# A change to a kernel

A Trainium2 kernel in raw Bass. Each change is traced through the code before it is run; then its result is given, and at the end why.

## The inputs

From the reference program:

~~~python
D_MODEL = 1024
BATCH = 1
SEQ = 512
DEPTH = 1
GRID_W = 64
CTX_LEN = 256
D_MIX = D_MODEL
GLA_WIDTH = D_MIX // 2
POOL_WIDTH = D_MIX - GLA_WIDTH
GLA_HEADS = 4
GLA_DV = GLA_WIDTH // GLA_HEADS
GLA_DK = GLA_DV // 2
GLA_QK = GLA_HEADS * GLA_DK
GATE_RANK = 16
GATE_NORMALIZER = 16.0
GLA_CHUNK = 64
POOL_GROUPS = 4
POOL_GC = POOL_WIDTH // POOL_GROUPS
POOL_WINDOWS = (2, 4, 8, 16)
N_EXPERTS = 32
TOP_K = 4
D_FF = D_MODEL
SWIGLU_LIMIT = 7.0
SWIGLU_ALPHA = 1.702
EXPERT_BLOCK = 128
N_MOD = 6
EPS = 1e-6
D_IN = 2 * GLA_QK + 2 * GLA_WIDTH + 2 * GATE_RANK + POOL_WIDTH
SPLIT_POINTS = (GLA_QK, 2 * GLA_QK, 2 * GLA_QK + GLA_WIDTH, 2 * GLA_QK + 2 * GLA_WIDTH,
                2 * GLA_QK + 2 * GLA_WIDTH + GATE_RANK, 2 * GLA_QK + 2 * GLA_WIDTH + 2 * GATE_RANK)
DEPTH_2 = 2
PLE_DIM = 256
ROPE_THETA = 10000.0
NORM_EPS = 1e-6
Q_BLOCK = 128
RET_WIDTH = D_MODEL // 2
RET_HEADS = 8
RET_HEAD_DIM = RET_WIDTH // RET_HEADS
RET_CHUNK = 128
S5_GROUP = 16
S5_STATE = 64
def setup_inputs(seed=0):
    out = dict(first_inputs(seed))
    for name, value in second_inputs(seed + 1).items():
        if name != "x":
            out[name + "_2"] = value
    return out
def setup_inputs(seed=0):
    import zlib
    import numpy as np
    out = dict(_drawn_inputs(seed))
    spreads = {}
    factors = {'gla_norm_w': 4.098, 'b_gu': 5.493, 'b_down': 6.488, 'diff_lambda_q1_2': 6.033}
    for name, (base, spread) in spreads.items():
        noise = np.random.default_rng([zlib.crc32(name.encode()), seed]).standard_normal(out[name].shape)
        drawn = base * np.exp(spread * noise) if base else spread * noise
        out[name] = __import__('jax').numpy.asarray(drawn.astype(out[name].dtype))
    for name, factor in factors.items():
        out[name] = (out[name] * factor).astype(out[name].dtype)
    return out
~~~

## The kernel

This version passes the check below. Parts that the changes do not touch are left out, as marked.

~~~python
import numpy as np
import concourse.bass as bass
from concourse import mybir
F32 = mybir.dt.float32
F32R = mybir.dt.float32r
BF16 = mybir.dt.bfloat16
I32 = mybir.dt.int32
U32 = mybir.dt.uint32
ALU = mybir.AluOpType
ACT = mybir.ActivationFunctionType
AX = mybir.AxisListType
EPS = 1e-6
# ... lines 13 to 67 left out
        lo = w // 2
# ... lines 69 to 84 left out
    at, out = 0, {}
# ... lines 86 to 101 left out
class Side:
    def __init__(self, e, sem, at, frees):
        self.e, self.sem, self.at, self.frees = e, sem, at, frees
        self.n, self.seen, self.jobs, self.slow = 0, {}, [], []
        self.u, self.limit, self.squares, self.loop, self.pair = 0, None, 2, None, False
    def wait_ge(self, sem, value):
        if value > self.seen.get(sem, 0):
            self.seen[sem] = value
            if self.loop is None:
                self.e.wait_ge(sem, value)
            else:
                j, per, after = self.loop
                self.e.wait_ge(sem, j * per.get(sem, 0) + value)
                self.e.sem_inc(after, 1)
# ... lines 116 to 125 left out
        self.at[key if isinstance(key, tuple) else (key,)] = self.n
    def own(self):
        self.wait_ge(self.sem, self.n)
    def free(self, name):
        if not self.at.known:
            self.frees.setdefault(name, []).append((self.sem, self.n))
# ... lines 132 to 137 left out
    def step(self):
        if not self.advance(self.jobs) or self.pair:
            self.advance(self.slow)
    def finish_jobs(self):
        while self.jobs:
            self.step()
# ... lines 144 to 146 left out
class Vector(Side):
    def tt(self, o, x, y, op, key=None):
        self.own()
        self.inc(self.e.tensor_tensor(o, x, y, op), key)
    def ts(self, o, x, s1, s2, op0, op1, key=None):
        self.own()
        if op1 is None:
            self.inc(self.e.tensor_scalar(o, x, s1, None, op0), key)
        else:
            self.inc(self.e.tensor_scalar(o, x, s1, s2, op0, op1), key)
    def stt(self, o, x, s, y, op0, op1, key=None):
        self.own()
        self.inc(self.e.scalar_tensor_tensor(out=o, in0=x, scalar=s, in1=y, op0=op0, op1=op1), key)
    def copy(self, o, x, key=None):
        self.own()
        self.inc(self.e.tensor_copy(o, x), key)
    def recip(self, o, x, key=None):
        self.own()
        self.inc(self.e.reciprocal(o, x), key)
# ... lines 166 to 175 left out
    def act(self, o, x, f, key=None, bias=None, scale=None, accum=None):
        kw = {}
        if bias is not None:
            kw["bias"] = bias
        if scale is not None:
            kw["scale"] = scale
        if accum is not None:
            kw["accum_out"] = accum
        self.own()
        self.inc(self.e.activation(o, x, f, **kw), key)
    def copy(self, o, x, key=None):
        self.act(o, x, ACT.Copy, key)
class Tensor(Side):
    def __init__(self, e, sem, at, frees, banks, ident):
        Side.__init__(self, e, sem, at, frees)
        self.banks, self.ident = banks, ident
        self.turn, self.inuse, self.cur, self.prev = 0, [], {}, {}
    def turns(self, sem, at, loop):
        x = Tensor(self.e, sem, at, self.frees, self.banks, self.ident)
        x.loop = loop
        return x
    def bank(self, name, held=(), at=None):
        b = at
        while b is None:
            b = self.turn % 8
            self.turn += 1
            if b in held or b in self.inuse:
                b = None
        self.banks[name] = b
        self.prev[name] = self.cur.get(b)
        self.cur[b] = name
        return b
    def claim(self, name):
        for sem, value in self.frees.get(self.prev[name], ()):
            self.wait_ge(sem, value)
    def mm(self, o, l_, r_, start, stop, key=None, count=False):
        ins = self.e.matmul(o, l_, r_, start=start, stop=stop, skip_group_check=True)
        if count or key is not None:
            self.inc(ins, key)
# ... lines 215 to 220 left out
        self.e.matmul(o, x, self.ident, start=start, stop=False, is_transpose=True, skip_group_check=True)
    def tp(self, o, x, key=None, count=False):
        k = x.shape[0]
        ins = self.e.transpose(o, x, self.ident[0:k, 0:k])
        if count or key is not None:
            self.inc(ins, key)
# ... lines 227 to 232 left out
        self.before = slot[3]
# ... lines 234 to 257 left out
def build(nc, ins, out):
    TOFF, _ = table_offsets()
    I = ins
# ... lines 261 to 263 left out
    KC = sb("KC", [128, 256])
# ... lines 265 to 274 left out
    PS = nc.alloc_psum_tensor("ps", [128, 4096], F32)
    PB = [PS[:, i * 512:(i + 1) * 512] for i in range(8)]
    hm_d = nc.dram_tensor("hm_scratch", (512, 1024), F32).ap()
    y_d = nc.dram_tensor("y_scratch", (NBLK * 128, 1024), F32).ap()
    ident = KC[:, 0:128]
    ones = KC[:, 128:256]
# ... lines 281 to 294 left out
    def pe(*key):
        return s_pe, at_pe[key]
    def dve(*key):
        return s_dve, at_dve[key]
    def act(*key):
        return s_act, at_act[key]
    def pool(*key):
        return s_pool, at_pool[key]
    def loaded(name):
        return s_ld.get(name), n_ld.get(name, 0)
# ... lines 305 to 310 left out
    def a(lo, n, shape=None):
        v = ar[:, lo:lo + n]
        return v if shape is None else v.rearrange("p (a b) -> p a b", b=shape)
    def r(lo, n, shape=None):
        v = arr[:, lo:lo + n]
        return v if shape is None else v.rearrange("p (a b) -> p a b", b=shape)
    def place(at, n, split=False):
# ... lines 318 to 322 left out
    def bank_of(name):
        return PB[banks[name]] if name in banks else PB[0]
# ... lines 325 to 328 left out
    def barrier_of(q, key):
        for table, s_ in ((at_pe, s_pe), (at_dve, s_dve), (at_act, s_act)):
            q.wait_ge(s_, table["all", key])
# ... lines 332 to 348 left out
        m, o, lo = u.kt * u.n, (u.i % NUNIT) * UNIT, u.w.base + u.k0 * u.n
# ... lines 350 to 364 left out
            q.inc(q.e.tensor_tensor(lo, raw, h.bitcast(F32), ALU.subtract), (st.tag, "lo", i))
# ... lines 366 to 368 left out
        h, _, lo = unit_tiles(u)
# ... lines 370 to 377 left out
        st.lo = lambda i: dve(tag, "lo", i)
# ... lines 379 to 381 left out
    def plan_cols(st, w, kt, lo, n, split=True):
# ... lines 383 to 394 left out
    for lo, n in ((0, 512), (1536, 128), (512, 512), (1024, 512), (1568, 512)):
# ... lines 396 to 444 left out
    X = main_stream("x", [x for x in OLD if x not in LENT])
# ... lines 446 to 504 left out
    def dense_pe(p, st, name, widths, x_of, kt, mode="fm", ntile=4, n=512, after=None, between=None):
        for c, width in enumerate(widths):
            nt = (width // 128) if mode == "fm" else ntile
            bs = [p.bank((name, c, m)) for m in range(nt)]
            p.inuse.extend(bs)
            k0 = 0
            while k0 < kt:
                u, h, l_ = take_unit(p, st)
                last = k0 + u.kt == kt
                for m in range(nt):
                    key = (name, c, m)
                    o = PB[bs[m]]
                    if m == 0:
                        p.wait_ge(*st.lo(u.i))
                    if k0 == 0:
                        p.claim(key)
                    for k in range(u.kt):
                        kk = k0 + k
                        end = k == u.kt - 1
                        stop = last and end
                        if mode == "fm":
                            xh, xl, tok = x_of(kk)
                            if tok is not None:
                                p.wait_ge(*tok)
                            ms = slice(m * 128, (m + 1) * 128)
                            p.mm3(o[:, 0:n], (h[:, k, ms], l_[:, k, ms]), (xh, xl), kk == 0, stop,
                                  key if stop else None, end)
                        else:
                            xh, xl, tok = x_of(kk, m)
                            if tok is not None:
                                p.wait_ge(*tok)
                            p.mm3(o[:, 0:width], (xh, xl), (h[:, k, :], l_[:, k, :]), kk == 0, stop,
                                  key if stop else None, end)
                    if last and after is not None:
                        after(c, m)
                i = k0 // (UNIT // width)
                k0 += u.kt
                p.note((st.tag, "used", u.i))
                if between is not None and c == 0:
                    between(i)
                if not last:
                    p.step()
            for b in bs:
                p.inuse.remove(b)
            p.step()
# ... lines 550 to 614 left out
        for name, at, n, half, src in R1:
            load(q, "rows", rows[at:at + n, half * 128:half * 128 + 128], src)
    def load_pe(p):
        p.wait_ge(*loaded("kc"))
        p.wait_ge(*loaded("x"))
# ... lines 620 to 624 left out
        p.wait_ge(*loaded("ctx"))
# ... lines 626 to 631 left out
        p.wait_ge(*loaded("rows"))
# ... lines 633 to 663 left out
    def sumsq_pe(p, tag, nk, T, sq, mat=None, held=()):
        b = p.bank(("sumsq", tag), held)
        for k in range(nk):
            p.wait_ge(*act("square", tag, k))
# ... lines 668 to 670 left out
    def root1_dve(v, tag, nk, T, r_, scale):
        v.wait_ge(*pe("sumsq", tag, nk - 1))
        v.ts(r_, bank_of(("sumsq", tag))[:, 0:T], scale, EPS, ALU.mult, ALU.add, ("var", tag))
        v.free(("sumsq", tag))
    def root2_act(q, tag, r_):
        q.wait_ge(*dve("var", tag))
        q.act(r_, r_, ACT.Sqrt, ("root", tag))
    def root3_dve(v, tag, r_):
        v.wait_ge(*act("root", tag))
# ... lines 680 to 752 left out
    def mod_pe(p):
        sumsq_pe(p, "x", 8, 512, sq1)
        sumsq_pe(p, "ctx", 8, 256, sq1)
        turn = []
        for c in FIRST:
# ... lines 758 to 763 left out
            turn = [part]
# ... lines 765 to 790 left out
    def hn_low(v, s, k):
        v.wait_ge(*act("hn high", s, k))
# ... lines 793 to 833 left out
        for lo, n, xh, xl in ((0, 512, HXh, HXl), (512, 256, HCh, HCl)):
# ... lines 835 to 883 left out
        for lo, n in ((0, 512), (512, 256)):
# ... lines 885 to 935 left out
    def pw(lo, n, shape=None):
# ... lines 937 to 977 left out
        for lo, dst, nm in ((0, B0, "s5_b_re_2"), (64, B0, "s5_b_im_2"), (64, BI, "s5_b_re_2"), (0, BI, "s5_b_im_2")):
            load(g, "s5b", dst[lo:lo + 64, :, :], I[nm][0].rearrange("g p c -> p g c"))
        for lo, nm in ((0, "s5_c_re_2"), (64, "s5_c_im_2")):
# ... lines 981 to 988 left out
    def s5_pool(g):
        g.wait_ge(*loaded("s5b"))
# ... lines 991 to 1005 left out
        for s_ in range(8):
# ... lines 1007 to 1032 left out
        for s_ in s_kst:
            g.wait_ge(s_, 8 * 16)
        g.wait_ge(*loaded("zero"))
# ... lines 1036 to 1097 left out
    def s5_small_act(q):
        q.wait_ge(*loaded("s5p"))
# ... lines 1100 to 1120 left out
    def s5_small_pe(p):
        b = p.bank("s5 l")
        p.wait_ge(*loaded("s5p"))
# ... lines 1124 to 1131 left out
        p.wait_ge(*loaded("s5c"))
# ... lines 1133 to 1137 left out
        p.wait_ge(*loaded("s5jm"))
# ... lines 1139 to 1170 left out
    def s5_large_dve(v):
        v.wait_ge(*loaded("s5b16"))
# ... lines 1173 to 1214 left out
    def gates_pe(p):
        p.wait_ge(*loaded("wgk"))
# ... lines 1217 to 1227 left out
    def gates_dve(v):
# ... lines 1229 to 1236 left out
        v.wait_ge(*loaded("scan"))
# ... lines 1238 to 1252 left out
    def gates_act(q):
        yield
        for h in range(2):
            q.wait_ge(*dve("gk", 2 * h + 1, 512))
            if h:
                q.wait_ge(*dve("gate sums", 1))
# ... lines 1259 to 1294 left out
        q.act(KM, QM, ACT.Exp, scale=-1.0 / 16)
        q.act(QM, QM, ACT.Exp, scale=1.0 / 16)
        q.act(QBs[ci % 2], BC[:, cb, 0:512], ACT.Exp, ("e all", ci), scale=1.0 / 16)
    def decay_products(v, ci):
        ht = ci // 2
# ... lines 1300 to 1305 left out
    def gla_pe(p):
        for ht in range(2):
            OB = [p.bank(("o", ht, hl)) for hl in range(2)]
            p.inuse.extend(OB)
            for d in range(2):
# ... lines 1311 to 1321 left out
                for hl in range(2):
# ... lines 1323 to 1325 left out
                    for j in range(4):
                        js = slice(j * 128, (j + 1) * 128)
# ... lines 1328 to 1330 left out
                for hl in range(2):
# ... lines 1332 to 1334 left out
                    for j in range(4):
                        js = slice(j * 128, (j + 1) * 128)
# ... lines 1337 to 1376 left out
    def head_norm_act(q, ht):
        for hl in range(2):
            q.wait_ge(*pe("o", 2 * ht + 1, hl))
            q.wait_ge(*pe("poolw", 3))
            if ht:
                q.wait_ge(*pe("sumsq", ("head", 0, hl), 0))
# ... lines 1383 to 1405 left out
        for ht in range(2):
# ... lines 1407 to 1430 left out
    def gla_dve(v):
        for ht in range(2):
            for d in range(2):
# ... lines 1434 to 1441 left out
                v.wait_ge(*loaded("mask"))
# ... lines 1443 to 1492 left out
    def tile_pe(p, k):
# ... lines 1494 to 1499 left out
        if k == 0:
            p.claim("ssq")
            p.claim("logits")
            p.wait_ge(*loaded("router"))
# ... lines 1504 to 1513 left out
    def shift_pe(p):
        bs = [p.bank(("shift", c)) for c in range(3)]
        p.wait_ge(*loaded("router"))
# ... lines 1517 to 1519 left out
        p.wait_ge(*dve("shift parts"))
# ... lines 1521 to 1553 left out
        def f(c, m):
            kk = c * 4 + m
            v.wait_ge(*pe(name, c, m))
            b = bank_of((name, c, m))[:, :]
            if gcol is None:
                v.tt(hk(kk), b, hk(kk), ALU.add, ("resid", tag, kk))
            else:
                v.stt(hk(kk), b, gcol(kk), hk(kk), ALU.mult, ALU.add, ("resid", tag, kk))
            v.free((name, c, m))
            if tag is not None:
                v.jobs.append(tile_dve(v, kk))
# ... lines 1565 to 1567 left out
    def parts(lo, nk):
# ... lines 1569 to 1572 left out
    def split_dve(v, tag, hl, src, ks=range(8)):
        for k in ks:
            v.wait_ge(*act("high", tag, k))
            v.tt(hl[1][:, k, :], src(k), hl[0][:, k, :].bitcast(F32), ALU.subtract, ("parts", tag, k))
    def of_parts(tag, hl):
        return lambda k: (hl[0][:, k, :], hl[1][:, k, :], dve("parts", tag, k))
# ... lines 1579 to 1581 left out
    def biases_pool(g):
# ... lines 1583 to 1593 left out
        g.wait_ge(*loaded("bias"))
# ... lines 1595 to 1649 left out
        add = resid(v, "out", lambda k: M(2, k), "mlp")
# ... lines 1651 to 1663 left out
    def router_dve(v):
# ... lines 1665 to 1668 left out
        v.wait_ge(*act("root mlp"))
        v.recip(rt, rs, "rms mlp")
        v.wait_ge(*act("root parts"))
        v.tt(R3[:, :, 2], rs.rearrange("p (t x) -> p t x", x=2)[:, :, 0], R3[:, :, 0], ALU.subtract, "root parts")
    def router_act(q):
        q.finish_all()
        q.wait_ge(*dve("var"))
        q.act(rs, rt, ACT.Sqrt, "root mlp")
        q.act(R3[:, :, 0:2].bitcast(F32R), rs.rearrange("p (t x) -> p t x", x=2), ACT.Copy, ("root parts",))
        q.wait_ge(*pe("root row"))
        q.copy(rrow, bank_of("root row")[0:3, :], "root row")
        q.free("root row")
        q.wait_ge(*dve("rms mlp"))
        for t in range(4):
            for h in range(2):
# ... lines 1684 to 1686 left out
                q.act(xs[t % 2][:, h * 512:(h + 1) * 512], bank_of(("hmt", t, h))[:, :], ACT.Copy,
                      scale=rt[:, 2 * t:2 * t + 1])
# ... lines 1689 to 1693 left out
    def router_pe(p):
# ... lines 1695 to 1698 left out
        p.wait_ge(*dve("root parts"))
# ... lines 1700 to 1702 left out
    def rows_out_pe(p, t):
        for h in range(2):
# ... lines 1705 to 1709 left out
            p.wait_ge(*act("root row"))
# ... lines 1711 to 1744 left out
    def route_dve(v):
# ... lines 1746 to 1758 left out
        for name in ("tri", "iota", "tok", "pmod", "sel"):
            v.wait_ge(*loaded("t_" + name))
# ... lines 1761 to 1765 left out
        sums = bank_of("ranks")[:, 128:256].rearrange("p (t e) -> p t e", e=32)
# ... lines 1767 to 1855 left out
    def halves_dve(v, z, name, hi, lo):
        v.wait_ge(*z.act("high", *name))
# ... lines 1858 to 1860 left out
        p.bank(name, at=0)
        p.claim(name)
        p.bank(name, at=1)
# ... lines 1864 to 1892 left out
    def gu_pe(p, z, e, i, what, lhs, after=None):
# ... lines 1894 to 1995 left out
    def gather_rows(g, i, idx, s_):
        g.e.indirect_dma_start(out=XG[i], out_offset=None, in_=hm_d,
                               in_offset=bass.IndirectOffsetOnAxis(ap=idx, axis=0)).then_inc(s_, 16)
    def moe_pool(g):
        g.wait_ge(*dve("idx"))
        g.wait_ge(*pe("hmt", 3, 1))
        for s_ in s_hm:
            g.wait_ge(s_, 32)
# ... lines 2004 to 2022 left out
    LW.lo = lambda i: (s_lv, lt_dve["l", "lo", i])
# ... lines 2024 to 2033 left out
    def turns_done(q):
        for s_ in [s_lp, s_lv, s_la, s_lg, s_lx, s_ly] + s_lw:
            q.wait_ge(s_, per.get(s_, 0))
    def looped(q, name, body):
        sem_, at = LOOPS[name]
# ... lines 2039 to 2106 left out
    def xw(lo, n, shape=None):
# ... lines 2108 to 2173 left out
    def combine_pe(p):
        ob = p.bank("ssq0")
        p.inuse.append(ob)
        def sums(t):
# ... lines 2178 to 2201 left out
    scaled = a(23040, 512)
# ... lines 2203 to 2215 left out
    def first_dve(v):
        for k in range(8):
            v.wait_ge(*act("hn high", "mix0", k))
# ... lines 2219 to 2221 left out
        S = bank_of("ssq0")[:, 0:8].rearrange("p (t s) -> p t s", s=2)
# ... lines 2223 to 2237 left out
        def f(i):
            if i == 0:
                for name, dg in (("dg2", dg2), ("dg1", dg1)):
                    b = p.bank(("rms", name))
                    p.wait_ge(*dve(name))
                    p.claim(("rms", name))
                    for m in range(4):
                        p.mm(PB[b][:, m * 128:(m + 1) * 128], ones, dg[:, m, :], m == 0, m == 3,
                             ("rms", name) if m == 3 else None)
        return f
    def first_beside_act(q):
        def f(i):
            if i == 0:
                q.wait_ge(*pe("rms", "dg2"))
                q.copy(RBr, bank_of(("rms", "dg2"))[:, :], ("r", "mix0"))
                q.free(("rms", "dg2"))
        return f
    def first_beside_dve(v):
        def f(i):
            if i == 0:
                v.wait_ge(*loaded("t_sin"))
                v.wait_ge(*loaded("t_cos"))
                v.wait_ge(*act("r", "mix0"))
                v.tt(rotc["cos"], rotc["cos"], RBr, ALU.mult)
                v.tt(rotc["sin"], rotc["sin"], RBr, ALU.mult)
                v.wait_ge(*pe("rms", "dg1"))
                for k in range(8):
                    v.stt(hk(k), hk(k), C("nfin", k), bank_of(("rms", "dg1"))[:, :], ALU.mult, ALU.mult)
                v.free(("rms", "dg1"))
# ... lines 2267 to 2269 left out
    def low_dve(v, tag, gain, kk):
        v.wait_ge(*act("hn high", tag, kk))
# ... lines 2272 to 2281 left out
        def f(c, m):
            kk = 4 * c + m
            q.wait_ge(*dve("resid", tag, kk))
            if gain is not None:
                high_act(q, tag, gain, kk)
            if kk >= 3:
                q.wait_ge(*dve("acc", tag, kk - 2))
            q.act(sq2[kk % 2] if kk else ACC, hk(kk), ACT.Square, ("sq", tag, kk))
        return f
    def resid2(v, name, tag=None, gain=None, r=None):
        def f(c, m):
            kk = 4 * c + m
            v.wait_ge(*pe(name, c, m))
            b = bank_of((name, c, m))[:, :]
            if r is None:
                v.tt(hk(kk), b, hk(kk), ALU.add, ("resid", tag, kk))
            else:
                v.tt(scaled, b, r, ALU.mult)
                v.tt(hk(kk), scaled, hk(kk), ALU.add, ("resid", tag, kk))
            v.free((name, c, m))
            if tag is not None:
                if m:
                    carried_dve(v, tag, gain, kk - 1)
                if m == 3:
                    carried_dve(v, tag, gain, kk)
# ... lines 2307 to 2314 left out
    def root_act(q, tag):
        q.wait_ge(*dve("var", tag))
# ... lines 2317 to 2323 left out
    def beside_pe(p, tag):
        def f(i):
            if i == 0:
                sums_pe(p, tag)
            if i == 1:
                b = p.bank(("rms", tag))
                p.wait_ge(*dve("dg", tag))
                p.claim(("rms", tag))
                for m in range(4):
                    p.mm(PB[b][:, m * 128:(m + 1) * 128], ones, dgn[:, m, :], m == 0, m == 3,
                         ("rms", tag) if m == 3 else None)
        return f
    def beside_act(q, tag):
        def f(i):
            if i == 0:
                root_act(q, tag)
            if i == 1:
                q.wait_ge(*pe("rms", tag))
                q.copy(RB, bank_of(("rms", tag))[:, :], ("r", tag))
                q.free(("rms", tag))
        return f
    def beside_dve(v, tag, then=None):
        def f(i):
            if i == 0:
                root_dve(v, tag)
                for m in range(4):
                    v.ts(dgn[:, m, :], ident, rtn[:, 2 * m:2 * m + 1], None, ALU.mult, None, ("dg", tag))
            if i == 1:
                v.wait_ge(*act("r", tag))
                if then is not None:
                    then()
# ... lines 2355 to 2366 left out
    def rot_scale(v):
        for name in ("cos", "sin"):
            v.wait_ge(*loaded("again_" + name))
            v.tt(rotc[name], rotc[name], RB, ALU.mult)
    def rotate_pe(p, key, x):
        b = p.bank(("rot", key))
        p.wait_ge(*loaded("t_rot"))
# ... lines 2374 to 2389 left out
        def f(c, m):
            q.wait_ge(*pe(name, c, m))
            q.copy(dst(c, m), bank_of((name, c, m))[:, :], ("to rotate", (name, c, m)))
            q.free((name, c, m))
            q.jobs.append(rotate_act(q))
# ... lines 2395 to 2398 left out
        def f(c, m):
            if m % 2 == 0:
                q.wait_ge(*dve(*rooted))
                q.wait_ge(*pe(name, c, m))
                q.act(dst(c, m), bank_of((name, c, m))[:, :], ACT.Copy, (name, c, m), scale=col(m))
                q.free((name, c, m))
        return f
    def leave_dve(v, name, dst, col):
        def f(c, m):
            if m % 2 == 1:
                v.wait_ge(*pe(name, c, m))
                v.ts(dst(c, m), bank_of((name, c, m))[:, :], col(m), None, ALU.mult, None, (name, c, m))
                v.free((name, c, m))
        return f
    def leave_times(v, name, dst, r):
        def f(c, m):
            v.wait_ge(*pe(name, c, m))
            v.tt(dst(c, m), bank_of((name, c, m))[:, :], r, ALU.mult, (name, c, m))
            v.free((name, c, m))
        return f
    def then_act(q, name, dst, f_):
        def f(c, m):
            q.wait_ge(*dve(name, c, m))
            q.act(dst(c, m), dst(c, m), f_, (name, c, m))
        return f
    def leave_as(q, name, dst, f_):
        def f(c, m):
            q.wait_ge(*pe(name, c, m))
            q.act(dst(c, m), bank_of((name, c, m))[:, :], f_, (name, c, m))
            q.free((name, c, m))
# ... lines 2429 to 2435 left out
    def ret_pe(p):
        dense_pe(p, X, "q3", [512], hn("mix0"), 8, after=rot_after(p, "q3", lambda c, m: Q3[:, m, :]),
                 between=first_beside_pe(p))
# ... lines 2439 to 2466 left out
        for name, at in (("dt", 21504), ("kdec", 22528), ("qdec", 23040), ("cdec", 23680), ("b64", 23552), ("jm", 23696)):
            tab(g, name, at)
    def group_norm_pe(p, pr):
        b = p.bank(("gn mean", pr))
        p.wait_ge(*loaded("t_b64"))
# ... lines 2472 to 2477 left out
        p.wait_ge(*act("gn square", pr))
# ... lines 2479 to 2483 left out
    def group_norm_act(q, pr):
# ... lines 2485 to 2489 left out
        q.wait_ge(*dve("gn var", pr))
# ... lines 2491 to 2493 left out
    def group_norm_dve(v, pr):
# ... lines 2495 to 2501 left out
        v.wait_ge(*pe("gn var", pr))
        v.ts(OT, bank_of(("gn var", pr))[:, :], 1.0 / 64, EPS, ALU.mult, ALU.add, ("gn var", pr))
        v.free(("gn var", pr))
        yield
        v.wait_ge(*act("gn root", pr))
        v.recip(OT, OT)
# ... lines 2508 to 2512 left out
    def turned_in_pe(p):
        for j in range(4):
            for x in range(2):
# ... lines 2516 to 2518 left out
                for s_ in range(4):
                    p.tp(PB[b][0:64, s_ * 128:(s_ + 1) * 128], U3[:, j, 4 * x + s_::8], name if s_ == 3 else None)
# ... lines 2521 to 2525 left out
            for g in range(8):
                p.tp(PB[b][:, g * 64:(g + 1) * 64], ar[0:64, 6272 + g * 128:6272 + (g + 1) * 128],
# ... lines 2528 to 2548 left out
    def heads_pe(p):
        p.slow.append(turned_in_pe(p))
        for ch in range(3):
# ... lines 2552 to 2554 left out
            for pr in range(4):
                p.tp(PB[b][:, pr * 128:(pr + 1) * 128], K3[:, pr, ch * 128:(ch + 1) * 128], name if pr == 3 else None)
        for ch in range(3):
# ... lines 2558 to 2561 left out
            for pr in range(4):
                ps = slice(pr * 128, (pr + 1) * 128)
                p.mm(PB[b][:, ps], KT[:, ch, ps], V3[:, ch, ps], pr == 0, pr == 3, name if pr == 3 else None)
        for pr in range(4):
            ob = p.bank(("ret", pr))
            p.inuse.append(ob)
            for hl in range(2):
                h = 2 * pr + hl
                ps = slice(hl * 64, hl * 64 + 64)
# ... lines 2571 to 2573 left out
                for ch in range(4):
                    cs = slice(ch * 128, (ch + 1) * 128)
# ... lines 2576 to 2580 left out
                for ch in range(4):
                    cs = slice(ch * 128, (ch + 1) * 128)
                    p.mm(PB[ob][ps, cs], V3[:, ch, h * 64:(h + 1) * 64], SMs[hl][:, cs], ch == 0, False)
                p.wait_ge(*dve("states"))
                for ch in range(1, 4):
                    cs = slice(ch * 128, (ch + 1) * 128)
# ... lines 2587 to 2590 left out
            p.inuse.remove(ob)
            p.jobs.append(group_norm_pe(p, pr))
        p.finish_all()
    def heads_act(q):
        q.slow.append(turned_in_act(q))
        for pr in range(4):
# ... lines 2597 to 2600 left out
            q.jobs.append(group_norm_act(q, pr))
        q.finish_all()
    def decayed_dve(v):
        v.wait_ge(*loaded("t_qdec"))
        v.tt(QD.rearrange("p a (c t) -> p a c t", t=128), Q3.rearrange("p a (c t) -> p a c t", t=128),
             QD_.rearrange("p (a t) -> p a t", t=128).unsqueeze(2).to_broadcast([128, 4, 4, 128]), ALU.mult, "qd")
    def heads_dve(v):
        v.slow.append(turned_in_dve(v))
        v.wait_ge(*loaded("t_kdec"))
# ... lines 2610 to 2613 left out
        v.wait_ge(*loaded("t_cdec"))
        for ch in range(3):
            v.wait_ge(*pe("rs", ch))
            for pr in range(4):
# ... lines 2618 to 2620 left out
                else:
                    v.stt(RS[:, ch, pr, :], RS[:, ch - 1, pr, :], CD[:, pr:pr + 1], pu, ALU.mult, ALU.add, "states")
            v.free(("rs", ch))
        v.wait_ge(*loaded("t_dt"))
        for pr in range(4):
            for hl in range(2):
# ... lines 2627 to 2630 left out
                v.tt(SMs[hl].rearrange("p (c t) -> p c t", t=128),
                     bank_of(("rsc", pr, hl))[:, :].rearrange("p (c t) -> p c t", t=128),
                     DT[:, h * 128:(h + 1) * 128].unsqueeze(1).to_broadcast([128, 4, 128]), ALU.mult, ("rsc", pr, hl))
# ... lines 2634 to 2640 left out
            v.jobs.append(group_norm_dve(v, pr))
# ... lines 2642 to 2651 left out
    sp = parts(10240, 4)
    mxp = (r(8192, 4096, 512), r(14336, 4096, 512))
    def s5_in_pe(p):
        p.wait_ge(*loaded("s5mg"))
# ... lines 2656 to 2664 left out
        p.wait_ge(*loaded("t_jm"))
# ... lines 2666 to 2671 left out
        p.inuse.extend(range(4))
# ... lines 2673 to 2675 left out
        p.wait_ge(*loaded("s5kk"))
# ... lines 2677 to 2689 left out
    def s5_early_load(q):
        q.wait_ge(*dve("combined", 3))
        q.wait_ge(*act("weighted", 3))
        for s_ in s_kst:
            q.wait_ge(s_, 8 * 16)
# ... lines 2695 to 2705 left out
    def s5_scan_dve(v):
        v.copy(D0, R8.unsqueeze(2).to_broadcast([128, 32, 64]))
        v.fill(D0[:, :, 0:1], 0.0)
        v.wait_ge(*loaded("s5ww"))
# ... lines 2710 to 2714 left out
        v.tt(VV, VV, VI, ALU.subtract)
# ... lines 2716 to 2743 left out
    def s5_out_pe(p):
# ... lines 2745 to 2750 left out
        p.wait_ge(*loaded("s5gs"))
# ... lines 2752 to 2760 left out
        for j in range(4):
            yv = PB[j][:, :].rearrange("p (n t) -> p t n", t=8)
            for s_ in range(8):
                p.mm(yv[:, s_, :], YN[:, s_, j * 128:(j + 1) * 128], ident[0:64, 0:64], False, s_ == 7,
                     ("y5", j) if s_ == 7 else None)
        del p.inuse[:]
# ... lines 2767 to 2771 left out
        def f(c, m):
            v.wait_ge(*act("glu", 0, m))
            v.tt(MX2[:, 4 + m, :], SS3[:, m, :], a(2048 + m * 512, 512), ALU.mult, ("glu", m))
# ... lines 2775 to 2791 left out
    def ffn_pe(p, l):
        x = hn(f"ffn{l}")
        for f in range(2):
            kk = 0
            for n in HCH:
                dense_pe(p, X, ("gate", l, f, kk), [n], x, 8, between=beside_pe(p, f"ffn{l}") if f + kk == 0 else None)
                dense_pe(p, X, ("up", l, f, kk), [n], x, 8)
                kk += n // 128
            dense_pe(p, X, ("fdown", l, f), [512, 512], lambda k, f=f: (AH[:, k, :], AL[:, k, :], dve("hidden", l, f, k)), 11,
                     between=embedding_pe(p, l) if f else None)
    def ffn_act(q, l):
        for f in range(2):
            kk = 0
            for n in HCH:
# ... lines 2806 to 2809 left out
                def ev_u(c, m):
# ... lines 2811 to 2813 left out
                    q.act(AH[:, kk + m, :], sg[m], ACT.Copy, ("hidden", l, f, kk + m))
                dense(q, conv_hi, X, [n], 8, ev_g, between=beside_act(q, f"ffn{l}") if f + kk == 0 else None)
                dense(q, conv_hi, X, [n], 8, ev_u)
                kk += n // 128
            dense(q, conv_hi, X, [512, 512], 11, carried_act(q, f"ple{l}", gain_of(f"ple{l}")) if f else none,
                  between=embedding_act(q, l) if f else None)
    def ffn_dve(v, l):
        for f in range(2):
            kk = 0
            for n in HCH:
                gate, up = ("gate", l, f, kk), ("up", l, f, kk)
                def ev_u(c, m):
# ... lines 2826 to 2830 left out
                    v.tt(AL[:, kk + m, :], sg[m], AH[:, kk + m, :].bitcast(F32), ALU.subtract, ("hidden", l, f, kk + m))
# ... lines 2832 to 2837 left out
                dense(v, conv_lo, X, [n], 8, ev_g, between=beside_dve(v, f"ffn{l}") if f + kk == 0 else None)
                dense(v, conv_lo, X, [n], 8, ev_u)
                kk += n // 128
            if f:
                dense(v, conv_lo, X, [512, 512], 11, resid2(v, ("fdown", l, 1), f"ple{l}", gain_of(f"ple{l}"), RB),
                      between=embedding_dve(v, l))
# ... lines 2844 to 2852 left out
    def embedding_pe(p, l):
        def f(i):
            if i == 3:
                p.wait_ge(*loaded(f"p{l}"))
                for k in range(2):
                    name = ("pt", l, k)
                    b = p.bank(name)
                    p.claim(name)
                    for t in range(4):
                        p.tp(PB[b][:, t * 128:(t + 1) * 128], pt[:, t, k * 128:(k + 1) * 128], name if t == 3 else None)
        return f
    def embedding_act(q, l):
        def f(i):
            if i == 3:
                for k in range(2):
                    q.wait_ge(*pe("pt", l, k))
                    q.copy(pp[0][:, k, :], bank_of(("pt", l, k))[:, :], ("pt", l, k))
        return f
    def embedding_dve(v, l):
        def f(i):
            if i == 3:
                v.wait_ge(*pe("pt", l, 1))
                for k in range(2):
                    v.wait_ge(*act("pt", l, k))
                    v.tt(pp[1][:, k, :], bank_of(("pt", l, k))[:, :], pp[0][:, k, :].bitcast(F32), ALU.subtract,
                         ("pt", l, k))
                    v.free(("pt", l, k))
        return f
    def ple_pe(p, l):
        dense_pe(p, X, ("proj", l), [512, 512], lambda k: (pp[0][:, k, :], pp[1][:, k, :], dve("pt", l, k)), 2)
        dense_pe(p, X, ("pgate", l), [512, 512], hn(f"ple{l}"), 8, between=beside_pe(p, f"ple{l}"))
    def ple_act(q, l, nxt, gain):
# ... lines 2885 to 2900 left out
        dense(q, conv_hi, X, [512, 512], 2, leave_as(q, ("proj", l), lambda c, m: PJ[:, c * 4 + m, :], ACT.Copy))
        dense(q, conv_hi, X, [512, 512], 8, ev_g, between=beside_act(q, f"ple{l}"))
    def ple_dve(v, l, nxt, gain):
# ... lines 2904 to 2932 left out
        dense(v, conv_lo, X, [512, 512], 8, ev_g, between=beside_dve(v, f"ple{l}"))
    Q8 = a(8192, 4096, 512)
    K8 = a(12288, 4096, 512)
    V8 = a(16384, 4096, 1024)
    nlam, slc = a(21256, 1), a(21258, 1)
    lv_ = ar[0:1, 20992:21248].rearrange("p (i d) -> p i d", d=64)
    ls, le = ar[0:1, 21250:21252], a(21252, 2)
    def lam_act(q):
# ... lines 2941 to 2944 left out
        q.wait_ge(*dve("lam sums"))
# ... lines 2946 to 2948 left out
    def lam_dve(v):
        yield
        v.wait_ge(*loaded("lam"))
        for i in range(2):
            v.tt(lv_[:, 2 * i, :], lv_[:, 2 * i, :], lv_[:, 2 * i + 1, :], ALU.mult)
            v.reduce(ls[:, i:i + 1], lv_[:, 2 * i, :], ALU.add, "lam sums")
# ... lines 2955 to 2958 left out
        v.tt(nlam, le[:, 1:2], le[:, 0:1], ALU.subtract)
        v.ts(nlam, nlam, -LAMBDA_INIT, None, ALU.add, None)
        v.ts(slc, C("subln"), 1.0 - LAMBDA_INIT, None, ALU.mult, None)
        yield
    def lam_pe(p):
# ... lines 2964 to 2968 left out
        p.mm(PB[b][:, 0:2], ones[0:1, :], ls, True, True, "lam")
        yield
    def qkv_pe(p):
        p.jobs.append(lam_pe(p))
        dense_pe(p, X, "q8", [512, 512], hn("mix1"), 8, after=rot_after(p, "q8", lambda c, m: Q8[:, c * 4 + m, :]),
                 between=beside_pe(p, "mix1"))
        dense_pe(p, X, "k8", [512, 512], hn("mix1"), 8, after=rot_after(p, "k8", lambda c, m: K8[:, c * 4 + m, :]))
        dense_pe(p, X, "v8", [512, 512], hn_tm("mix1"), 8, mode="tm")
        p.finish_jobs()
    def qkv_act(q):
        q.jobs.append(lam_act(q))
        dense(q, conv_hi, X, [512, 512], 8, rot_act(q, "q8", lambda c, m: Q8[:, c * 4 + m, :]),
              between=beside_act(q, "mix1"))
        dense(q, conv_hi, X, [512, 512], 8, rot_act(q, "k8", lambda c, m: K8[:, c * 4 + m, :]))
        dense(q, conv_hi, X, [512, 512], 8,
              leave_act(q, "v8", lambda c, m: V8[:, m, c * 512:(c + 1) * 512], lambda m: rtn[:, 2 * m:2 * m + 1],
                        ("root", "mix1")), mode="tm")
        q.finish_jobs()
    def qkv_dve(v):
        v.jobs.append(lam_dve(v))
        dense(v, conv_lo, X, [512, 512], 8, rot_dve(v, "q8", lambda c, m: Q8[:, c * 4 + m, :]),
              between=beside_dve(v, "mix1", lambda: rot_scale(v)))
        dense(v, conv_lo, X, [512, 512], 8, rot_dve(v, "k8", lambda c, m: K8[:, c * 4 + m, :]))
        dense(v, conv_lo, X, [512, 512], 8,
              leave_dve(v, "v8", lambda c, m: V8[:, m, c * 512:(c + 1) * 512], lambda m: rtn[:, 2 * m:2 * m + 1]),
              mode="tm")
        v.finish_jobs()
# ... lines 2996 to 3006 stand in the diff
    def scores_pe(p, u):
        h, i = u // 4, u % 4
        nk = (i + 1) * 128
        for s_ in range(2):
            ps = slice(s_ * 64, s_ * 64 + 64)
            b = p.bank(("sc", u, s_), at=2 * (u % 2) + s_)
            p.claim(("sc", u, s_))
            p.mm(PB[b][:, 0:nk], Q8[ps, h, i * 128:nk], K8[ps, h, 0:nk], True, False, count=True)
# ... lines 3015 to 3022 stand in the diff
        for s_ in range(2):
            v.wait_ge(*pe("sc", u, s_))
            if u >= 3:
                v.wait_ge(*act("exp", u - 3))
            v.reduce(mxc[p][:, s_:s_ + 1], PB[2 * q + s_][:, 0:nk], ALU.max)
        v.ts(mxc[p], mxc[p], -0.125, None, ALU.mult, None, ("max", u))
    def exps_act(q, u):
        i, b, p = u % 4, u % 2, u % 3
        nk = (i + 1) * 128
        q.wait_ge(*dve("max", u))
        if u >= 3:
            q.wait_ge(*pe("tr", u - 3))
        for s_ in range(2):
            q.act(EE[p][s_][:, 0:nk], PB[2 * b + s_][:, 0:nk], ACT.Exp, ("exp", u),
# ... lines 3037 to 3059 stand in the diff
        q.wait_ge(*pe("tr", u))
        if u >= 2:
            q.wait_ge(*pe("pv", u - 2))
        q.copy(WT[p][:, 0:nk], PB[4 + p][:, 0:nk], ("wt", u))
        q.free(("tr", u))
    def values_pe(p, u):
        h, i, q = u // 4, u % 4, u % 2
        b = 6 + h % 2
        if i == 0:
            p.bank(("heads", h), at=b)
            p.claim(("heads", h))
# ... lines 3071 to 3121 stand in the diff
                scores_pe(p, n)
                masked_pe(p, n)
            if 2 <= n < 34:
# ... lines 3125 to 3156 stand in the diff
        for t in range(4):
            for h in range(2):
                name = ("tile out", t, h)
                b = p.bank(name)
                for k in range(4):
                    p.wait_ge(*dve("resid", "fin2", 4 * h + k))
                    p.wait_ge(*dve("gains out"))
                    if k == 0:
                        p.claim(name)
                    p.mm(PB[b][:, k * 128:(k + 1) * 128], hk(4 * h + k)[:, t * 128:(t + 1) * 128], dgo[:, 4 * h + k, :],
                         k == 0, k == 3, name if k == 3 else None)
            if t == 0:
                sums_pe(p, "fin2")
    def gains_dve(v):
        for k in range(8):
            v.ts(dgo[:, k, :], ident, C("fin2", k), None, ALU.mult, None, "gains out")
    def out_tiles_act(q):
        root_act(q, "fin2")
        for t in range(4):
            q.wait_ge(*dve("root", "fin2"))
# ... lines 3177 to 3179 left out
            q.act(ob_[t % 2][:, 512:1024], bank_of(("tile out", t, 1))[:, :], ACT.Copy, ("tile out", t),
                  scale=rtn[:, 2 * t:2 * t + 1])
            q.free(("tile out", t, 1))
    def out_tiles_dve(v):
        root_dve(v, "fin2")
        for t in range(4):
# ... lines 3186 to 3188 left out
            v.ts(ob_[t % 2][:, 0:512], bank_of(("tile out", t, 0))[:, :], rtn[:, 2 * t:2 * t + 1], None, ALU.mult, None,
                 ("tile out", t))
            v.free(("tile out", t, 0))
    def program_pe(p):
# ... lines 3193 to 3208 left out
        all_wait(p, "experts done")
        loop_pe(p)
        p.u = 0
        combine_pe(p)
        ret_pe(p)
        all_wait(p, "ret in")
        all_wait(p, "ret qd")
        heads_pe(p)
        all_wait(p, "ret done")
        s5_in_pe(p)
        lend(p)
        s5_out_pe(p)
        all_wait(p, "s5 done")
        dense_pe(p, X, "glu", [512], of_parts("ss", sp), 4)
        all_wait(p, "glu done")
        dense_pe(p, X, "out2", [512, 512], of_parts("mix2", mxp), 8)
        ffn_pe(p, 0)
        ple_pe(p, 0)
# ... lines 3227 to 3233 stand in the diff
    def program_act(q):
        load_act(q)
        all_wait(q, "cols")
        mod_act(q)
        q.slow, q.pair = [s5_small_act(q)], True
        proj_act(q)
        all_wait(q, "proj")
        q.slow += [pool_act(q), s5_large_act(q), ada_act(q, 4), ada_act(q, 5), ada_act(q, 6), s5_turn_act(q)]
        q.slow += [ada_act(q, c) for c in range(7, 10)]
        gla_act(q)
        out_act(q)
        q.pair = False
        router_act(q)
        route_act(q)
        q.note(("all", "moe"))
        moe_act(q)
        rows_stored(q)
        all_wait(q, "experts done")
# ... lines 3252 to 3279 left out
    def program_dve(v):
# ... lines 3281 to 3319 left out
        dense(v, conv_lo, X, [512, 512], 8, resid2(v, "oproj", "ffn1", gain_of("ffn1")))
# ... lines 3321 to 3340 left out
    def program_sp(s):
# ... lines 3342 to 3357 left out
        for s_ in s_out:
            s.wait_ge(s_, 32)
    LOOPS.update(p=(s_lp, lt_pe), v=(s_lv, lt_dve), a=(s_la, lt_act), g=(s_lg, lt_pool), s=(None, Table()))
    dry = Dry()
    program_pe(Tensor(dry, s_pe, at_pe, frees, banks, ident))
# ... lines 3363 to 3370 left out
    with nc.Block() as block:
        @block.tensor
        def _(eng):
            program_pe(Tensor(eng, s_pe, at_pe, frees, banks, ident))
# ... lines 3375 to 3409 left out
~~~

## The check

Each version is built for the chip and then run in the instruction-level simulator with its race detector on. The run must end, and the outputs must be finite and agree with the reference within bounds. A version can fail by a data race, a semaphore race, a deadlock, NaN or inf, wrong values, a read of memory that it has not written, or a refusal by the build. The simulator fills memory that was never written with NaN and refuses most reads of bytes that still belong to an earlier tile. The race detector takes semaphore waits and drains, with what follows from them, as order. Queue order serves between TensorE's matmuls and transposes, except in the row-tile case below; on another engine it does not order a compute instruction's write after an earlier compute instruction's read, whatever the distance. It also counts as data races, when nothing orders them, two engines on one PSUM bank and 32-partition quadrant, reads included; two matmuls from different row tiles of one tiling mode into one bank and quadrant; and two Pool instructions in which different Q7 cores both read or both write the same 16 partitions, the cores being counted from each operand's start partition. A wait on an engine's compute instruction covers its earlier compute instructions. Most reads of SBUF or PSUM bytes last written under another tensor's name are refused, padding included.

## Change 1, to the kernel above

~~~diff
--- before.py
+++ after.py
@@ -2996,11 +2996,12 @@
     OO = a(0, 4096, 512)
     EE = [[a(4096, 512), a(4608, 512)], [a(5120, 512), a(5632, 512)], [a(20480, 512), a(22528, 512)]]
     WT = [a(6144 + p * 512, 512) for p in range(2)]
-    DG = [[a(lo, 128), a(lo + 128, 128)] for lo in (7168, 7424, 23040)]
     caus = a(7680, 128)
+    causb, identb = a(7824, 64).bitcast(BF16), a(7888, 64).bitcast(BF16)
+    hsum, hrms = a(7952, 32), a(7984, 32)
     mxc = [a(7808 + 2 * p, 2) for p in range(3)]
     dnc = [a(7816 + 2 * p, 2) for p in range(3)]
-    sqh, rrh = a(21504, 512), a(22016, 512)
+    sqh = a(21504, 512)
     OHL = (r(8192, 4096, 512), r(12288, 4096, 512))
     def caus_load(q):
         tab(q, "caus", 7680)
@@ -3015,8 +3016,8 @@
     def masked_pe(p, u):
         i = u % 4
         for s_ in range(2):
-            p.wait_ge(*loaded("t_caus"))
-            p.mm(PB[2 * (u % 2) + s_][:, i * 128:(i + 1) * 128], ident, caus, False, True, ("sc", u, s_))
+            p.wait_ge(*dve("mask"))
+            p.mm(PB[2 * (u % 2) + s_][:, i * 128:(i + 1) * 128], identb, causb, False, True, ("sc", u, s_))
     def exps_dve(v, u):
         i, q, p = u % 4, u % 2, u % 3
         nk = (i + 1) * 128
@@ -3037,23 +3038,21 @@
                   bias=mxc[p][:, s_:s_ + 1], scale=0.125, accum=dnc[p][:, s_:s_ + 1])
             q.free(("sc", u, s_))
     def weights_dve(v, u):
-        p = u % 3
+        p, nk = u % 3, (u % 4 + 1) * 128
         v.wait_ge(*act("exp", u))
         v.recip(dnc[p], dnc[p])
         v.tt(dnc[p][:, 1:2], dnc[p][:, 1:2], nlam, ALU.mult)
-        if u >= 3:
-            v.wait_ge(*pe("tr", u - 3))
-        for s_ in range(2):
-            v.ts(DG[p][s_], ident, dnc[p][:, s_:s_ + 1], None, ALU.mult, None, ("dg", u))
+        e0, e1 = EE[p][0][:, 0:nk], EE[p][1][:, 0:nk]
+        v.ts(e1, e1, dnc[p][:, 1:2], None, ALU.mult, None)
+        v.stt(e0, e0, dnc[p][:, 0:1], e1, ALU.mult, ALU.add, ("diff", u))
     def turned_pe(p, u):
         i, q, x = u % 4, u % 2, u % 3
         b = p.bank(("tr", u), at=4 + q)
-        p.wait_ge(*dve("dg", u))
+        p.wait_ge(*dve("diff", u))
         p.claim(("tr", u))
         for j in range(i + 1):
             js = slice(j * 128, (j + 1) * 128)
-            p.mm(PB[b][:, js], EE[x][0][:, js], DG[x][0], j == 0, False)
-            p.mm(PB[b][:, js], EE[x][1][:, js], DG[x][1], False, j == i, ("tr", u) if j == i else None)
+            p.tp(PB[b][:, js], EE[x][0][:, js], ("tr", u) if j == i else None)
     def turned_act(q, u):
         i, p = u % 4, u % 2
         nk = (i + 1) * 128
@@ -3071,51 +3070,48 @@
         p.wait_ge(*act("wt", u))
         for j in range(i + 1):
             js = slice(j * 128, (j + 1) * 128)
-            p.mm(PB[b][:, i * 128:(i + 1) * 128], V8[:, j, h * 128:(h + 1) * 128], WT[q][:, js],
+            p.mm(PB[b][:, i * 128:(i + 1) * 128], WT[q][:, js], V8[:, j, h * 128:(h + 1) * 128],
                  i == 0 and j == 0, j == i, ("pv", u) if j == i else None)
+    def head_act(q, u):
+        h, i = u // 4, u % 4
+        if h and i < 3:
+            head_sum(q, h - 1, i)
         if i == 3:
-            p.jobs.append(head_pe(p, h))
-    def head_pe(p, h):
-        b = 6 + h % 2
-        yield
-        p.wait_ge(*act("head square", h))
-        p.mm(PB[b][:, :], ones, sqh, True, True, ("head", h))
-        yield
-        yield
-        yield
-    def head_act(q, h):
-        b = 6 + h % 2
-        if h:
-            head_high(q, h - 1)
-        q.wait_ge(*pe("pv", 4 * h + 3))
-        q.copy(OO[:, h, :], PB[b][:, :])
-        q.act(sqh, PB[b][:, :], ACT.Square, ("head square", h))
-        yield
-        yield
-        q.wait_ge(*dve("head var", h))
-        q.act(rrh, rrh, ACT.Sqrt, ("head root", h))
-        yield
-        yield
+            q.wait_ge(*pe("pv", u))
+            q.copy(OO[:, h, :], PB[6 + h % 2][:, :], ("head", h))
+            q.free(("heads", h))
+            if h:
+                head_sum(q, h - 1, 3)
+    def head_sum(q, h, i):
+        js = slice(i * 128, (i + 1) * 128)
+        q.act(sqh[:, js], OO[:, h, js], ACT.Square, "head sums", accum=hsum[:, 4 * h + i:4 * h + i + 1])
+    def scaled_by(h):
+        return (dve if h % 2 == 0 else act)("scaled", h)
+    def head_turn_pe(p, h):
+        b = p.bank(("ht", h), at=h % 4)
+        p.inuse.append(b)
+        p.wait_ge(*scaled_by(h))
+        p.claim(("ht", h))
+        for i in range(4):
+            js = slice(i * 128, (i + 1) * 128)
+            p.tp(PB[b][:, js], OO[:, h, js], ("ht", h) if i == 3 else None)
+        p.inuse.remove(b)
+    def head_scale_act(q, h):
+        q.wait_ge(*dve("head rms"))
+        for i in range(4):
+            js = slice(i * 128, (i + 1) * 128)
+            q.act(OO[:, h, js], OO[:, h, js], ACT.Copy, ("scaled", h), scale=hrms[:, 4 * h + i:4 * h + i + 1])
+    def head_scale_dve(v, h):
+        x = OO[:, h, :].rearrange("p (i d) -> p i d", d=128)
+        v.tt(x, x, hrms[:, 4 * h:4 * h + 4].unsqueeze(2).to_broadcast([128, 4, 128]), ALU.mult, ("scaled", h))
     def head_high(q, h):
-        q.wait_ge(*dve("head", h))
-        q.copy(OHL[0][:, h, :], OO[:, h, :], ("high", "oo", h))
-    def head_dve(v, h):
-        b = 6 + h % 2
-        yield
-        if h:
-            head_low(v, h - 1)
-        yield
-        v.wait_ge(*pe("head", h))
-        v.ts(rrh, PB[b][:, :], 1.0 / 128, EPS, ALU.mult, ALU.add, ("head var", h))
-        v.free(("heads", h))
-        yield
-        v.wait_ge(*act("head root", h))
-        v.recip(rrh, rrh)
-        v.stt(OO[:, h, :], OO[:, h, :], slc, rrh, ALU.mult, ALU.mult, ("head", h))
-        yield
+        q.wait_ge(*pe("ht", h))
+        q.act(OHL[0][:, h, :], bank_of(("ht", h))[:, :], ACT.Copy, ("high", "oo", h), scale=slc)
     def head_low(v, h):
         v.wait_ge(*act("high", "oo", h))
-        v.tt(OHL[1][:, h, :], OO[:, h, :], OHL[0][:, h, :].bitcast(F32), ALU.subtract, ("parts", "oo", h))
+        v.stt(OHL[1][:, h, :], bank_of(("ht", h))[:, :], slc, OHL[0][:, h, :].bitcast(F32), ALU.mult, ALU.subtract,
+              ("parts", "oo", h))
+        v.free(("ht", h))
     def attn_pe(p):
         for n in range(35):
             if n < 32:
@@ -3125,32 +3121,59 @@
                 turned_pe(p, n - 2)
             if n >= 3:
                 values_pe(p, n - 3)
-            p.step()
-        p.finish_jobs()
-        p.turn = 0
+        p.turn = 4
+        for h in range(4):
+            head_turn_pe(p, h)
+    def heads_between_pe(p):
+        def f(i):
+            if i < 2:
+                head_turn_pe(p, 4 + 2 * i)
+                head_turn_pe(p, 5 + 2 * i)
+        return f
     def attn_act(q):
         caus_load(q)
-        for n in range(35):
+        for n in range(36):
             if n < 32:
                 exps_act(q, n)
             if 2 <= n < 34:
                 turned_act(q, n - 2)
-            if n >= 3 and n % 4 == 2:
-                q.jobs.append(head_act(q, (n - 3) // 4))
-            q.step()
-        q.finish_jobs()
-        head_high(q, 7)
+            if n >= 4:
+                head_act(q, n - 4)
+        for i in range(4):
+            head_sum(q, 7, i)
+        q.wait_ge(*dve("head var"))
+        q.act(hrms, hrms, ACT.Sqrt, "head root")
+        head_scale_act(q, 1)
+        head_high(q, 0)
+        head_scale_act(q, 3)
+        head_high(q, 1)
+        head_high(q, 2)
+        head_scale_act(q, 5)
+        head_high(q, 3)
+        head_scale_act(q, 7)
+        for h in range(4, 8):
+            head_high(q, h)
     def attn_dve(v):
-        for n in range(35):
+        v.wait_ge(*loaded("t_caus"))
+        v.copy(identb, ident)
+        v.copy(causb, caus, "mask")
+        for n in range(33):
             if n < 32:
                 exps_dve(v, n)
-            if 1 <= n < 33:
+            if n >= 1:
                 weights_dve(v, n - 1)
-            if n >= 3 and n % 4 == 2:
-                v.jobs.append(head_dve(v, (n - 3) // 4))
-            v.step()
-        v.finish_jobs()
-        head_low(v, 7)
+        v.wait_ge(*act("head sums"))
+        v.ts(hrms, hsum, 1.0 / 128, EPS, ALU.mult, ALU.add, "head var")
+        v.wait_ge(*act("head root"))
+        v.recip(hrms, hrms, "head rms")
+        head_scale_dve(v, 0)
+        head_scale_dve(v, 2)
+        head_low(v, 0)
+        head_scale_dve(v, 4)
+        head_low(v, 1)
+        head_scale_dve(v, 6)
+        for h in range(2, 8):
+            head_low(v, h)
     ob_ = [a(9216, 1024), a(10240, 1024)]
     dgo = a(8192, 1024, 128)
     def out_tiles_pe(p):
@@ -3227,7 +3250,7 @@
         qkv_pe(p)
         all_wait(p, "qkv done")
         attn_pe(p)
-        dense_pe(p, X, "oproj", [512, 512], of_parts("oo", OHL), 8)
+        dense_pe(p, X, "oproj", [512, 512], of_parts("oo", OHL), 8, between=heads_between_pe(p))
         ffn_pe(p, 1)
         ple_pe(p, 1)
         out_tiles_pe(p)
~~~

### Trace

**Step 1. The hunks in order.**
- Layout: `DG` and `rrh` go. `causb` 7824–7887, `identb` 7888–7951, `hsum` 7952–7983 and `hrms` 7984–8015 arrive.
- `masked_pe`: bf16 operands, and a wait on `dve("mask")` in place of the load.
- `weights_dve`: combines both softmaxes in place in `EE`. The wait on `pe("tr", u - 3)` goes.
- `turned_pe`: one transpose per block into bank 4+q.
- `values_pe`: operands swapped. The head jobs go.
- Head functions: square sums on ACT, scale, transpose into banks 0–3, high and low parts.
- `attn_*`: new loops, `p.turn = 4`.
- `oproj`: heads 4–7 are turned through `between`.

**Step 2. Layout.** `caus` ends at 7808, `mxc` at 7814 and `dnc` at 7822. The new words run from 7824 to 8016, and `Q8` starts at 8192. No printed name of this phase overlaps them. A bf16 view of 64 words gives 128 columns, as both matmul operands need. Whether an earlier phase keeps something in 7824–8015 is on left-out lines.

**Step 3. The mask.** Who writes `identb` and `causb` before the first read? DVE waits on `loaded("t_caus")`, then copies `identb` and then `causb` under "mask". PE waits on `dve("mask")`, which covers the earlier copy. `caus_load` is issued at the top of `attn_act`, so nothing circles. The group opens with an fp32 matmul, `True, False`, and the bf16 one adds into fp32 PSUM on columns i*128 to (i+1)*128. An identity in bf16 is exact. The mask's value is not printed; a large negative number in normal use survives bf16.

**Step 4. The combined weights.** With u=3, p=0: ACT's `exps_act` waits `pe("tr", 0)` before writing `EE[0]`, and `tr` 0 waited `dve("diff", 0)`. So the writes to `EE[0]` and `dnc[0]` follow DVE's work for u=0 and PE's read. DVE then waits `act("exp", 3)`. The removed `tr` wait protected only `DG`; for `EE` the wait in `exps_act` does that work. In-place `ts` and `stt` read and write identical addresses, and `own()` precedes each. `e0*d0 + e1*d1*nlam` equals the old sum of two diagonal products.

**Step 5. Transpose and values.** For u=7 (h=1, i=3), four transposes fill bank 5. The PSUM page says a transpose overwrites, so clearing bits for the bank harms nothing. The output is [key, query]. `mm(..., WT[q][:, js], V8[:, j, ...])` gives [query, d] in columns i*128. Start is true only at i=0, j=0; later tiles find clear bits on disjoint columns and overwrite, then add over j. Values are right, now token-major.

**Step 6. Head banks.** `("heads", h)` uses bank 6+h%2. ACT copies it in `head_act` at u=4h+3 and frees it there, and no other engine reads that bank now. Head 2 claims at PE trip n=11; ACT copied head 0 at its trip n=7. Could ACT's wait on `pe("pv", 3)` at trip 7 stall PE? PE issues pv 3 at trip 6, needing `wt` 3 (ACT trip 5) and `diff` 4 for `tr` 4 (DVE trip 5). The scores claim of trip 6 needs `exp` 4. All are earlier, so the loop moves. The last trips give u=31 at n=35, and PE's pv 31 at n=34.

**Step 7. Sums.** Head h-1 is summed at u=4h..4h+3, and head 7 after the loop, so all 32 columns of `hsum` are written. Is the accumulator seeded? `dnc` is reused after `recip` by the same call without clearing, so `accum_out` overwrites. DVE waits `act("head sums")`, whose table value is the last of 32. The chain var, Sqrt, `recip`, "head rms" alternates with waits.

**Step 8. Turning and parts.** PE: ht0 in bank 0 waits `dve("scaled", 0)` and claims `("sc", 30, 0)`, freed by ACT. ht1 waits `act("scaled", 1)`. ACT order: s1, high0, s3, high1, high2, s5, high3, s7, high4–7. DVE order: s0, s2, low0, s4, low1, s6, low2–7. high0 needs ht0, which needs s0; low0 needs high0; high1 needs ht1; high2 needs ht2, which needs s2; s5 follows. No circle arises for heads 0–3. ACT and DVE read the same bank, but `head_low` waits on "high" first. `slc` is [128,1] over d, which is the partition after the transpose. OHL covers `Q8` and `K8`, whose last reads precede ht0 on PE.

**Step 9. Heads 4–7 inside `oproj`.** Does some unit need parts that its own `between` produces? With n units of two k-tiles: unit 0 takes k 0–1, `between(0)` turns 4 and 5, unit 1 takes 2–3, `between(1)` turns 6 and 7, unit 2 takes 4–5. With four tiles a unit, unit 1 would need parts 6 before ht6. `embedding_pe` acts at `i == 3` in a dense of 11 tiles of width 512; four per unit would give only i = 0, 1, 2. So a unit has at most three tiles, and at three, unit 1 needs 3–5 only. The order holds.

**Step 10. Banks in `oproj`.** `p.turn = 4` gives banks 4–7 for c=0, so ht4–ht7 in banks 0–3 do not meet them. ht4 claims `("ht", 0)`, freed by low0. For c=1 banks 0–3 claim `("ht", 4..7)`, freed by `head_low`.

**Step 11. Weight conversion.** ht4 sits after unit 0 on PE, and unit 0 waits `p.wait_ge(*st.lo(u.i))`. DVE's and ACT's `dense` for `oproj` come after `attn_dve` and `attn_act`, which end with high and low of heads 4–7 and so need ht4–ht7. If `oproj` units 0 and 1 were converted only inside that dense, DVE would wait on PE and PE on DVE for ever. If the stream is converted ahead in the previous dense, the circle is absent. The lines of `dense` and `conv_lo` are left out. `Side` carries `u` and `limit`, and `lend(p)` exists, which fits a stream that runs ahead up to a limit, though the printed code does not settle it.

**Step 12. Weighing.** Arithmetic, banks and slot reuse close on printed lines. The riskiest new access is PE's turn of heads 4–7 behind `oproj` unit 0; bank reuse there closes with `v.free(("ht", h))`, while its progress rests on conversion ahead. The forecast is a pass, with a deadlock there as the main alternative.

Verdict before the run: it passes the check (chance of passing: 69 in 100).

### Result

The version passed the check. It also gave the right result on a Trainium2 chip.

## Why change 1 passed

A near version failed with a data race:

~~~text
PsumBankConflict: PSUM bank conflict (core 0): Activation READ(ps) and the earlier PE WRITE(ps) both use PSUM bank 6, partitions 0-31, and nothing orders them: the earlier instruction is PE instruction #10449 and engine Activation is only synchronized with PE instructions through #10447.
Prior Instruction I-13099 :  PE Matmult out=[dt.float32@ps_set+3200:[[4096, 128], [1, 128]]] in=[dt.float32@arena_49_set+17408:[[24064, 128], [1, 128]], dt.float32@arena_49_set+6784:[[24064, 128], [1, 128]]] start_tensor_calc=False stop_tensor_calc=True tile_size=(128, 128) tile_position=(0, 0)  update:S[s_pe_done]++1
[cut]
~~~

From that version to this one:

~~~diff
--- before.py
+++ after.py
@@ -3075,11 +3075,15 @@
     def head_act(q, u):
         h, i = u // 4, u % 4
-        b = 6 + h % 2
+        if h and i < 3:
+            head_sum(q, h - 1, i)
+        if i == 3:
+            q.wait_ge(*pe("pv", u))
+            q.copy(OO[:, h, :], PB[6 + h % 2][:, :], ("head", h))
+            q.free(("heads", h))
+            if h:
+                head_sum(q, h - 1, 3)
+    def head_sum(q, h, i):
         js = slice(i * 128, (i + 1) * 128)
-        q.wait_ge(*pe("pv", u))
-        q.act(sqh[:, js], PB[b][:, js], ACT.Square, "head sums", accum=hsum[:, u:u + 1])
-        if i == 3:
-            q.copy(OO[:, h, :], PB[b][:, :], ("head", h))
-            q.free(("heads", h))
+        q.act(sqh[:, js], OO[:, h, js], ACT.Square, "head sums", accum=hsum[:, 4 * h + i:4 * h + i + 1])
     def scaled_by(h):
         return (dve if h % 2 == 0 else act)("scaled", h)
@@ -3136,4 +3140,6 @@
             if n >= 4:
                 head_act(q, n - 4)
+        for i in range(4):
+            head_sum(q, 7, i)
         q.wait_ge(*dve("head var"))
         q.act(hrms, hrms, ACT.Sqrt, "head root")
~~~

The easiest place to break is ACT's read of bank 6 or 7 while PE is still filling it for one head. `head_act` touches the bank only at `i == 3`, after `q.wait_ge(*pe("pv", u))`. By then all four blocks of the head are written, the next head uses the other bank, and head h+2 must claim what `q.free(("heads", h))` releases. The squares are taken from `OO`, in SBUF.

The near version squared `PB[b][:, js]` after every `pv`. The message's output 3200 is 3072+128, bank 6, block i=1. Its operands 17408 and 6784 give V8 j=1, head 0, and `WT[1]` block 1, so #10449 is the last matmul of pv 1. By the printed issue order, #10447 is likely the last transpose of `tr` 2, on which ACT waited in `turned_act`. The read is therefore likely the square of block 0 in ACT's trip 4. PE's pv 1 needs only `wt` 1, so nothing orders the two. Disjoint columns do not help: the rule, in the message and on the PSUM page, goes by bank and 32-partition quadrant.

The trace in hindsight. Step 6 decided it: ACT "copies it in `head_act` at u=4h+3 and frees it there", so the bank is read once, when full. It did not ask what a read between blocks would do, which is the near version's fault.

Step 5 is false in "The PSUM page says a transpose overwrites": the page says that of 1- and 2-byte elements, and these are fp32. For whole-bank packing it supports transposes that all carry `first_mm`; the flag of `transpose` is not printed.

Steps 2, 3, 9 and 11 rested partly on left-out lines: earlier tenants of 7824–8015, the mask's value, the unit size, and conversion ahead of `oproj`. The run ended with right values, so the deadlock doubt of step 11 is settled for this build.

To carry over. When a statistic is moved onto a PSUM accumulator that is filled block by block, check that no other engine reads the bank before its last block is written, unless that read is ordered with the writes before and after it: when nothing orders them, disjoint columns of one bank and quadrant still conflict.
